# A change to a kernel

A Trainium2 kernel in Tile for eight cores. Each change is traced through the code before it is run; then its result is given, and at the end why.

## The inputs

From the reference program:

~~~python
D_MODEL = 1024
BATCH = 1
SEQ = 256
DEPTH = 2
HEAD_DIM = 64
N_HEADS_A = 4
N_HEADS_B = 4
N_HEADS_C = 4
N_HEADS_D = 4
WA = N_HEADS_A * HEAD_DIM
WB = N_HEADS_B * HEAD_DIM
WC = N_HEADS_C * HEAD_DIM
WD = N_HEADS_D * HEAD_DIM
MIX_WIDTH = WA + WB + WC + WD
DIFF_HALF = HEAD_DIM // 2
Q_BLOCK = 128
MOBA_BLOCK = 256
MOBA_TOPK = 3
DSA_Q_RANK = 128
DSA_KV_RANK = 128
IDX_HEADS = 4
IDX_DIM = 64
DSA_TOPK_MAX = 256
T5_BUCKETS = 32
T5_MAX_DIST = 128
N_BIAS_HEADS = N_HEADS_A + N_HEADS_B + N_HEADS_D
D_FF = 2816
CONV_WIDTH = 3
EPS = 1e-6
NEG = -1e30
SPLIT_SIZES = (WA, WA, WA,
               WB, WB, WB,
               WC, WC, WC, N_HEADS_C, WC,
               DSA_Q_RANK, DSA_KV_RANK, IDX_DIM, IDX_HEADS)
IN_COLS = sum(SPLIT_SIZES)
kernel_name = "hybrid_parallel_heads_diff_moba_fox_dsa_convffn"
_drawn_inputs = setup_float32
def setup_float32(seed: int = 0) -> dict:
    key = jax.random.key(0)
    ks = jax.random.split(key, 20)
    f32 = jnp.float32
    def nrm(k, shape, scale):
        return jax.random.normal(k, shape, f32) * scale
    return {
        "x": nrm(ks[0], (BATCH, SEQ, D_MODEL), 1.0),
        "c": nrm(ks[1], (BATCH, D_MODEL), 1.0),
        "w_ada": nrm(ks[2], (DEPTH, D_MODEL, 6 * D_MODEL), D_MODEL ** -0.5),
        "b_ada": nrm(ks[3], (DEPTH, 6 * D_MODEL), 0.02),
        "norm1_gain": 1.0 + nrm(ks[4], (DEPTH, D_MODEL), 0.02),
        "w_in": nrm(ks[5], (DEPTH, D_MODEL, IN_COLS), D_MODEL ** -0.5),
        "f_bias": 2.0 + nrm(ks[6], (DEPTH, N_HEADS_C), 0.5),
        "diff_lambda": nrm(ks[7], (DEPTH, 4, DIFF_HALF), 0.1),
        "diff_subln_gain": 1.0 + nrm(ks[8], (DEPTH, HEAD_DIM), 0.02),
        "w_dq_up": nrm(ks[9], (DEPTH, DSA_Q_RANK, WD), DSA_Q_RANK ** -0.5),
        "w_didx_q": nrm(ks[10], (DEPTH, DSA_Q_RANK, IDX_HEADS * IDX_DIM), DSA_Q_RANK ** -0.5),
        "w_dkv_up": nrm(ks[11], (DEPTH, DSA_KV_RANK, 2 * WD), DSA_KV_RANK ** -0.5),
        "w_out": nrm(ks[12], (DEPTH, MIX_WIDTH, D_MODEL), MIX_WIDTH ** -0.5),
        "t5_table": nrm(ks[13], (T5_BUCKETS, N_BIAS_HEADS), 0.5),
        "norm2_gain": 1.0 + nrm(ks[14], (DEPTH, D_MODEL), 0.02),
        "w_ffn_up": nrm(ks[15], (DEPTH, D_MODEL, 2 * D_FF), D_MODEL ** -0.5),
        "ffn_conv_w": nrm(ks[16], (DEPTH, CONV_WIDTH, 2 * D_FF), CONV_WIDTH ** -0.5),
        "ffn_conv_b": nrm(ks[17], (DEPTH, 2 * D_FF), 0.02),
        "w_ffn_down": nrm(ks[18], (DEPTH, D_FF, D_MODEL), D_FF ** -0.5),
        "final_gain": 1.0 + nrm(ks[19], (D_MODEL,), 0.02),
    }
def setup_float32(seed=0):
    import zlib
    import numpy as np
    out = dict(_drawn_inputs(seed))
    spreads = {}
    factors = {'norm1_gain': 4.199,
     'diff_lambda': 3.941,
     'diff_subln_gain': 7.942,
     'norm2_gain': 2.919,
     'ffn_conv_b': 3.515,
     'final_gain': 2.887}
    for name, (base, spread) in spreads.items():
        noise = np.random.default_rng([zlib.crc32(name.encode()), seed]).standard_normal(out[name].shape)
        drawn = base * np.exp(spread * noise) if base else spread * noise
        out[name] = __import__('jax').numpy.asarray(drawn.astype(out[name].dtype))
    for name, factor in factors.items():
        out[name] = (out[name] * factor).astype(out[name].dtype)
    return out
def setup_inputs():
    return {k: jnp.asarray(v).astype(jnp.bfloat16) for k, v in setup_float32(0).items()}
~~~

## The kernel

This version passes the check below. Parts that the changes do not touch are left out, as marked.

~~~python
import math
import numpy as np
import ml_dtypes
import concourse.bass as bass
from concourse import mybir
AF = mybir.ActivationFunctionType
ALU = mybir.AluOpType
AX = mybir.AxisListType
bf = mybir.dt.bfloat16
f32 = mybir.dt.float32
hf = mybir.dt.float16
RG = [list(range(8))]
# ... lines 13 to 25 left out
def _consts():
# ... lines 27 to 37 left out
    blob = np.zeros((128, 768), np.float32)
    blob[:, 0:128] = np.eye(128)
    blob[:, 128:256] = np.eye(128)[::-1]
    t = np.arange(128)[:, None]
    k = np.arange(256)[None, :]
    blob[:, 256:512] = (t <= k)
    blob[:, 512:768] = (t + 128 <= k)
    return e.astype(ml_dtypes.bfloat16), blob.astype(ml_dtypes.bfloat16)
def kernel(tc, ins, outs):
    nc = tc.nc
    out = outs[0]
    V, S, T, G = nc.vector, nc.scalar, nc.tensor, nc.gpsimd
    pid = nc.partition_id()
    h = pid // 2
    half = pid % 2
    e_np, blob_np = _consts()
    e_dram = nc.inline_tensor(e_np, name="c_onehot")
    blob_dram = nc.inline_tensor(blob_np, name="c_blob")
    scr = nc.dram_tensor("bias_rows", [4, 512], bf)
# ... lines 57 to 67 stand in the diff
        nc.scalar.dma_start(out=blob[:], in_=blob_dram[:, :])
        ident = blob[:, 0:128]
        flip = blob[:, 128:256]
        tri = blob[:, 256:768].rearrange("p (a k) -> p a k", a=2)
        wada = [P.tile([128, 8, 6, 128], bf, name=f"wada{l}") for l in range(2)]
        ada_src = [ins["w_ada"][l].rearrange("(p k) (j n) -> p k j n", k=8, j=6) for l in range(2)]
        def load_ada(l, j):
            nc.sync.dma_start(out=wada[l][:, :, j, :], in_=ada_src[l][:, :, j, bass.ds(pid * 128, 128)])
        load_ada(0, 0)
        load_ada(0, 1)
# ... lines 78 to 80 left out
        nc.gpsimd.dma_start(out=s1[0:12, :], in_=ins["b_ada"].rearrange("l (j n) -> (l j) n", j=6)[:, bass.ds(pid * 128, 128)])
# ... lines 82 to 84 left out
        wqk, wv, wg, wlat, wki, wdq, wdi, wdkv, wo, wup, wdn = ([None, None] for _ in range(11))
        for l in range(2):
# ... lines 87 to 89 left out
            wlat[l] = P.tile([128, 8, 324], bf, name=f"wlat{l}")
# ... lines 91 to 95 left out
            wup[l] = P.tile([128, 8, 2, 352], bf, name=f"wup{l}")
            wdn[l] = P.tile([128, 3, 1024], bf, name=f"wdn{l}")
        def load_lat(l):
            wi = ins["w_in"][l].rearrange("(k p) n -> p k n", p=128)
            nc.sync.dma_start(out=wlat[l][:], in_=wi[:, :, 2564:2888])
            (S.copy if l else V.tensor_copy)(wki[l][:], wlat[l][:, :, 256:320].unsqueeze(2).to_broadcast([128, 8, 2, 64]))
            nc.sync.dma_start(out=wdi[l][:], in_=ins["w_didx_q"][l])
            nc.sync.dma_start(out=wg[l][:], in_=wi[:, :, bass.ds(2308 + h * 64, 64)])
        def load_in(l):
            wi = ins["w_in"][l].rearrange("(k p) n -> p k n", p=128)
            abc = wi[:, :, 0:2304].rearrange("p k (g t n) -> p k g t n", g=3, t=3)
            for g in range(2):
                for t in range(2):
                    nc.sync.dma_start(out=wqk[l][:, :, t, g, :], in_=abc[:, :, g, t, bass.ds(h * 64, 64)])
            for g in range(3):
                nc.sync.dma_start(out=wv[l][:, :, g * 64:g * 64 + 64], in_=abc[:, :, g, 2, bass.ds(h * 64, 64)])
            for t in range(2):
                nc.sync.dma_start(out=wqk[l][:, :, t, 2, :], in_=abc[:, :, 2, t, bass.ds(h * 64, 64)])
            nc.sync.dma_start(out=wv[l][:, :, 192:193], in_=wi[:, :, bass.ds(2304 + h, 1)])
            nc.sync.dma_start(out=wdq[l][:], in_=ins["w_dq_up"][l][:, bass.ds(h * 64, 64)])
            nc.sync.dma_start(out=wdkv[l][:], in_=ins["w_dkv_up"][l].rearrange("p (a n) -> p a n", a=2)[:, :, bass.ds(h * 64, 64)])
        def load_wo(l):
            ws = ins["w_out"][l].rearrange("(pr tp hh d) n -> tp d pr hh n", pr=2, tp=2, hh=4)
            for tp in range(2):
                for pr in range(2):
                    nc.sync.dma_start(out=wo[l][tp * 64:tp * 64 + 64, pr], in_=ws[tp, :, pr])
        def load_ffn(l):
            wu = ins["w_ffn_up"][l].rearrange("(k p) n -> p k n", p=128)
            for g in range(2):
                nc.sync.dma_start(out=wup[l][:, :, g, :], in_=wu[:, :, bass.ds(g * 2816 + pid * 352, 352)])
            wd = ins["w_ffn_down"][l]
            nc.sync.dma_start(out=wdn[l][:, 0:2, :], in_=wd[0:256, :].rearrange("(a p) n -> p a n", p=128))
            nc.sync.dma_start(out=wdn[l][0:96, 2, :], in_=wd[256:352, :])
        def gate(tile_ap, src):
            V.tensor_copy(tile_ap, src)
        ewin = P.tile([33, 384], bf, name="ewin")
        nc.gpsimd.dma_start(out=ewin[:], in_=e_dram[:, bass.ds(128 - half * 128, 384)])
        tab = P.tile([33, 4], bf, name="tab")
        V.memset(tab[:], 0.0)
        V.memset(tab[32:33, :], 1.0)
        nc.gpsimd.dma_start(out=tab[0:32, 0:3], in_=ins["t5_table"].rearrange("b (g n) -> b g n", g=3)[:, :, bass.ds(h, 1)])
        load_lat(0)
        s2 = P.tile([16, 352], bf, name="s2")
        def load_conv():
            cw = ins["ffn_conv_w"].rearrange("l w n -> (l w) n")
            for g in range(2):
                nc.sync.dma_start(out=s2[8 * g:8 * g + 6, :], in_=cw[:, bass.ds(g * 2816 + pid * 352, 352)])
                nc.sync.dma_start(out=s2[8 * g + 6:8 * g + 8, :], in_=ins["ffn_conv_b"][:, bass.ds(g * 2816 + pid * 352, 352)])
        load_conv()
        epst = P.tile([128, 1], f32, name="epst")
        V.memset(epst[:], EPS)
        ones = P.tile([128, 128], bf, name="ones")
        V.memset(ones[:], 1.0)
        identf = P.tile([128, 128], f32, name="identf")
        V.tensor_copy(identf[:], ident)
        identh = P.tile([128, 128], hf, name="identh")
        V.tensor_copy(identh[:], ident)
        qscl = P.tile([128, 1], f32, name="qscl")
        V.memset(qscl[0:64, :], 32.0 ** -0.5)
        V.memset(qscl[64:128, :], 0.125)
        condf = P.tile([128, 8], f32, name="condf")
        sil0 = S.activation(condf[:], ct[:], AF.Silu)
        def lnexp_table(after):
            with tc.issue_after(after.ins):
                S.preload_act_table_set("natural_log_exp_and_others")
# ... lines 161 to 163 left out
        V.tensor_tensor(out=cond[:, :, 1], in0=condf[:], in1=cond[:, :, 0], op=ALU.subtract)
        pt = bank([128, 17], bf)
        T.transpose(pt[:], s1[:], ident[0:17, 0:17])
        cols = P.tile([128, 17], f32, name="cols")
        V.tensor_copy(cols[:], pt[:])
        pxt = bank([128, 2, 128], bf)
        for a in range(2):
            T.transpose(pxt[:, a, :], xs[:, a, :], ident)
        x = W.tile([128, 2, 128], f32, name="x", bufs=2)
        S.copy(x[:], pxt[:])
        mods = P.tile([128, 12], f32, name="mods")
        def do_mods(l, js):
            pm = bank([128, 6, 2])
            for j in js:
                for k in range(8):
                    T.matmul(pm[:, j, :], lhsT=wada[l][:, k, j, :], rhs=cond[:, k, :], start=k == 0, stop=k == 7)
            a, b = js[0], js[-1] + 1
            V.tensor_tensor(out=mods[:, l * 6 + a:l * 6 + b], in0=pm[:, a:b, 0], in1=cols[:, l * 6 + a:l * 6 + b], op=ALU.add)
            V.tensor_tensor(out=mods[:, l * 6 + a:l * 6 + b], in0=pm[:, a:b, 1], in1=mods[:, l * 6 + a:l * 6 + b], op=ALU.add)
        avec = P.tile([128, 4], f32, name="avec")
        def do_avec(l, n):
            c0 = l * 6 + n * 3 + 1
            V.scalar_tensor_tensor(out=avec[:, 2 * l + n:2 * l + n + 1], in0=mods[:, c0:c0 + 1], scalar=1.0,
                                   in1=cols[:, 12 + 2 * n + l:13 + 2 * n + l], op0=ALU.add, op1=ALU.mult)
        do_mods(0, [0, 1])
        do_avec(0, 0)
        def exchange(x, big, pay):
            sq = W.tile([128, 2, 128], bf, name="sq")
            S.activation(sq[:], x[:], AF.Square)
            pss = bank([128, 2])
            for a in range(2):
                T.matmul(pss[:, a:a + 1], lhsT=sq[:, a, :], rhs=ones[:, 0:1], start=True, stop=True)
            ssl = W.tile([128, 2], f32, name="ssl", bufs=2)
            V.tensor_copy(ssl[:], pss[:])
            ssg = W.tile([128, 8, 2], f32, name="ssg", bufs=2)
            with tc.collective(replica_groups=RG, shared_outs=[big, ssg[:]], sems=2) as cc:
                r1, r2 = cc.sems
                i1 = cc.remote_dma_broadcast_einops(big, pay, remote_sem=r1, repeat="R p f -> S p R f")
                i2 = cc.remote_dma_broadcast_einops(ssg[:], ssl[:], remote_sem=r2, repeat="R p f -> S p R f")
# ... lines 203 to 215 stand in the diff
            rst = W.tile([128, 2], f32, name="rst", bufs=2)
            lnt = W.tile([128, 2], f32, name="lnt")
            S.activation(lnt[:], sst[:], AF.Ln, scale=1.0 / 1024, bias=epst[:])
            S.activation(rst[:], lnt[:], AF.Exp, scale=-0.5)
            return sst, rst
        def rbc_of(sst):
            pb = bank([128, 2, 128])
            for a in range(2):
                T.matmul(pb[:, a, :], lhsT=sst[:, a:a + 1].to_broadcast([128, 128]), rhs=identf[:], start=True, stop=True)
            lnb = W.tile([128, 2, 128], f32, name="lnb")
            S.activation(lnb[:], pb[:], AF.Ln, scale=1.0 / 1024, bias=epst[:])
            rbc = W.tile([128, 2, 128], f32, name="rbc", bufs=2)
            S.activation(rbc[:], lnb[:], AF.Exp, scale=-0.5)
            return rbc
        pe_ = bank([4, 384])
        T.matmul(pe_[:], lhsT=tab[:], rhs=ewin[:], start=True, stop=True)
        rows = P.tile([4, 384], bf, name="rows")
        V.tensor_copy(rows[:], pe_[:])
        nc.sync.dma_start(out=scr[:, 0:384], in_=rows[:])
        bt = P.tile([128, 4, 256], bf, name="bt")
        nc.sync.dma_start(out=bt[:], in_=bass.AP(scr, 0, [[1, 128], [512, 4], [1, 256]]))
        load_in(0)
        fb = P.tile([128, 2], bf, name="fb")
        nc.sync.dma_start(out=fb[:], in_=ins["f_bias"][:, bass.ds(h, 1)].rearrange("l o -> o l").to_broadcast([128, 2]))
        dl = P.tile([128, 2, 4, 32], bf, name="dl")
# ... lines 241 to 247 stand in the diff
            pcv = bank([128, 3, 16], bf)
            for i in range(3):
                n = csz[i]
                T.transpose(pcv[0:n, i, :], s2[:, i * 128:i * 128 + n], ident[0:16, 0:16])
            for i in range(3):
                n = csz[i]
                V.tensor_copy(cvt[0:n, i, :], pcv[0:n, i, :])
        diag = [P.tile([128, 3, 2, 3, 128], hf, name=f"diag{l}") for l in range(2)]
        wsum = P.tile([128, 2, 3, 2], f32, name="wsum")
        def conv_setup(l):
            for i in range(3):
                n = csz[i]
                for g in range(2):
                    for w in range(3):
# ... lines 262 to 270 stand in the diff
            def proj(lhs, m, my):
                p = bank([m, 2, 129] if not my else [m, 129])
                for k in range(8):
                    if my:
                        T.matmul(p[:], lhsT=lhs(k), rhs=yg[:, k, bass.ds(half * 129, 129)], start=k == 0, stop=k == 7)
                    else:
                        T.matmul(p[:], lhsT=lhs(k), rhs=yg[:, k, :], start=k == 0, stop=k == 7)
                return p
            p_ql = proj(lambda k: wlat[l][:, k, 0:128], 128, True)
            sst, rst = rstd_of(ssg)
            rbc = rbc_of(sst)
            if l == 0:
                gate(wo[0][0:1, 0, 0, 0:1], rst[0:1, 0:1])
# ... lines 284 to 288 left out
                load_ffn(0)
                load_ada(1, 0)
                load_ada(1, 1)
            else:
                gate(wo[1][0:1, 0, 0, 0:1], rst[0:1, 0:1])
                load_wo(1)
                for j in range(2, 6):
                    load_ada(1, j)
                load_ffn(1)
# ... lines 298 to 319 stand in the diff
            qi = W.tile([128, 2, 128], hf, name="qi")
            S.copy(qi[:], p_qi[:])
            shb = yg[:, :, 128:129]
            p_bg = bank([128, 68])
            p_gw = bank([128, 68])
            for k in range(8):
                T.matmul(p_bg[:, 64:68], lhsT=shb[:, k].to_broadcast([128, 128]), rhs=wlat[l][:, k, 320:324], start=k == 0, stop=k == 7)
            for k in range(8):
                T.matmul(p_gw[:, 64:68], lhsT=yg[:, k, bass.ds(half * 129, 128)], rhs=wlat[l][:, k, 320:324], start=k == 0, stop=k == 7)
            for k in range(8):
                T.matmul(p_bg[:, 0:64], lhsT=shb[:, k].to_broadcast([128, 128]), rhs=wg[l][:, k, :], start=k == 0, stop=k == 7)
            for k in range(8):
                T.matmul(p_gw[:, 0:64], lhsT=yg[:, k, bass.ds(half * 129, 128)], rhs=wg[l][:, k, :], start=k == 0, stop=k == 7)
            bbg = W.tile([128, 68], f32, name="bbg")
            S.copy(bbg[:], p_bg[:])
            gw = W.tile([128, 68], f32, name="gw")
# ... lines 336 to 342 stand in the diff
                for b in range(2):
                    T.matmul(p_s[b][:, i, :], lhsT=qi[64 * b:64 * b + 64, i, :], rhs=kidx[64 * b:64 * b + 64].rearrange("p a n -> p (a n)"), start=True, stop=True)
            for b in range(2):
                S.activation(rl[b][:], p_s[b][:], AF.Relu, scale=0.125)
            p_kv = proj(lambda k: wlat[l][:, k, 128:256], 128, False)
            sc = bank([128, 256])
            T.matmul(sc[:], lhsT=flip, rhs=bt[:, 3, :], start=True, stop=False)
            for b in range(2):
                for i in range(2):
                    T.matmul(sc[:], lhsT=dg[:, 2 * i + b, :], rhs=rl[b][:, i, :], start=False, stop=b == 1 and i == 1)
            kvl = W.tile([128, 2, 128], hf, name="kvl")
            evac_full(p_kv, 128, kvl[:])
            p_qab = proj(lambda k: wqk[l][:, k, 0, 0:2, :], 128, True)
            p_kab = proj(lambda k: wqk[l][:, k, 1, 0:2, :], 128, False)
            qab = W.tile([128, 128], hf, name="qab")
            evac_my(p_qab, 128, qab[:], qscl[:])
            kab = W.tile([128, 2, 128], hf, name="kab")
            evac_full(p_kab, 128, kab[:])
            p_bb = bank([128, 193])
            for k in range(8):
                T.matmul(p_bb[:], lhsT=shb[:, k].to_broadcast([128, 128]), rhs=wv[l][:, k, 0:193], start=k == 0, stop=k == 7)
            bb = W.tile([128, 193], f32, name="bb")
            S.copy(bb[:], p_bb[:])
            vv = W.tile([128, 2, 192], hf, name="vv")
            fl = W.tile([128, 2], f32, name="fl")
            for a in range(2):
                p_v = bank([128, 193])
                for k in range(8):
# ... lines 371 to 388 stand in the diff
                for m in range(2):
                    dlv = dl[:, m].rearrange("p (a b) n -> p a b n", b=2)
                    V.tensor_tensor(out=prod[:, m], in0=dlv[:, :, 0, :], in1=dlv[:, :, 1, :], op=ALU.mult)
                V.tensor_reduce(out=dots[:], in_=prod[:], axis=AX.X, op=ALU.add)
                edots = P.tile([128, 2, 2], f32, name="edots")
                S.activation(edots[:], dots[:], AF.Exp)
                for m in range(2):
                    li = 0.8 - 0.6 * math.exp(-0.3 * m)
                    V.scalar_tensor_tensor(out=nlam[:, m:m + 1], in0=edots[:, m, 1:2], scalar=-li, in1=edots[:, m, 0:1], op0=ALU.add, op1=ALU.subtract)
                    V.tensor_scalar(out=gsub[:, m], in0=sg_[:, m], scalar1=1.0 - li, scalar2=None, op0=ALU.mult)
            bba = W.tile([128, 64], f32, name="bba")
            V.scalar_tensor_tensor(out=bba[:], in0=bb[:, 0:64], scalar=nlam[:, l:l + 1], in1=bb[:, 0:64], op0=ALU.mult, op1=ALU.add)
            p_qc = proj(lambda k: wqk[l][:, k, 0, 2, :], 64, True)
            p_kc = proj(lambda k: wqk[l][:, k, 1, 2, :], 64, False)
            qc = W.tile([64, 128], hf, name="qc")
            evac_my(p_qc, 64, qc[:], 0.125)
            kc = W.tile([64, 2, 128], hf, name="kc")
            evac_full(p_kc, 64, kc[:])
            sqq = W.tile([128, 384], bf, name="sqq")
            S.activation(sqq[:, 0:128], qlat[:], AF.Square)
            S.activation(sqq[:, 128:384], kvl[:].rearrange("p a n -> p (a n)"), AF.Square)
            p_ln = bank([128, 386])
            T.matmul(p_ln[:, 0:384], lhsT=ones[:], rhs=sqq[:], start=True, stop=True)
            for a in range(2):
                T.matmul(p_ln[:, 384 + a:385 + a], lhsT=sqq[:, 128 + a * 128:256 + a * 128], rhs=ones[:, 0:1], start=True, stop=True)
            lnl = W.tile([128, 386], f32, name="lnl")
            S.activation(lnl[:], p_ln[:], AF.Ln, scale=1.0 / 128, bias=epst[:])
            rll = W.tile([128, 386], f32, name="rll")
            S.activation(rll[:], lnl[:], AF.Exp, scale=-0.5)
# ... lines 418 to 424 left out
            tkb = W.tile([128, 256], bf, name="tkb")
            V.tensor_scalar(out=tkb[:], in0=wa[:], scalar1=REPL, scalar2=NEG, op0=ALU.not_equal, op1=ALU.mult)
            sums = W.tile([128, 5], f32, name="sums")
            nmx = W.tile([128, 5], f32, name="nmx")
            def softmax(i, pl):
                V.tensor_reduce(out=nmx[:, i:i + 1], in_=pl[:], axis=AX.X, op=ALU.max, negate=True)
                p = W.tile([128, 256], hf, name="prob", bufs=3)
                S.activation(p[:], pl[:], AF.Exp, bias=nmx[:, i:i + 1], accum_out=sums[:, i:i + 1])
                return p
            def flat(t):
                return t.rearrange("p a n -> p (a n)")
            def logits(q, k, extra):
                pl = bank([128, 256])
                T.matmul(pl[:], lhsT=q, rhs=k, start=True, stop=False)
                for i, (a, b) in enumerate(extra):
                    T.matmul(pl[:], lhsT=a, rhs=b, start=False, stop=i == len(extra) - 1)
                return pl
            def transp(p):
                pp = bank([128, 2, 128], hf)
                for a in range(2):
                    T.transpose(pp[:, a, :], p[:, a * 128:a * 128 + 128], identh[:])
                t = W.tile([128, 2, 128], hf, name="pT", bufs=3)
                S.copy(t[:], pp[:])
                return t
            def pv(po, i, t, v):
                for a in range(2):
                    T.matmul(po[:, i, :], lhsT=t[:, a, :], rhs=v[:, a, :], start=a == 0, stop=a == 1)
            lA1 = logits(qab[0:32, :], flat(kab[0:32]), [(flip, bt[:, 0, :])])
            lA2 = logits(qab[32:64, :], flat(kab[32:64]), [(flip, bt[:, 0, :])])
            lB = logits(qab[64:128, :], flat(kab[64:128]), [(flip, bt[:, 1, :])])
# ... lines 455 to 461 stand in the diff
            V.scalar_tensor_tensor(out=qd[:], in0=p_qd[:], scalar=0.125, in1=rll[0:64, 0:128], op0=ALU.mult, op1=ALU.mult)
            p_kd = bank([64, 256])
            T.matmul(p_kd[:], lhsT=wdkv[l][:, 0, :], rhs=flat(kvl[:]), start=True, stop=True)
            kd = W.tile([64, 256], hf, name="kd")
            V.tensor_tensor(out=kd[:], in0=p_kd[:], in1=rll[0:64, 128:384], op=ALU.mult)
            p_vd = bank([128, 2, 64])
            for a in range(2):
                T.matmul(p_vd[:, a, :], lhsT=kvl[:, a, :], rhs=wdkv[l][:, 1, :], start=True, stop=True)
# ... lines 470 to 485 stand in the diff
            V.tensor_tensor(out=n2[:], in0=rs[:, 1:2], in1=nlam[:, l:l + 1], op=ALU.mult)
            oa = W.tile([128, 64], f32, name="oa")
            V.scalar_tensor_tensor(out=oa[:], in0=po[:, 1, :], scalar=n2[:], in1=bba[:], op0=ALU.mult, op1=ALU.add)
            V.scalar_tensor_tensor(out=oa[:], in0=po[:, 0, :], scalar=rs[:, 0:1], in1=oa[:], op0=ALU.mult, op1=ALU.add)
            osq = W.tile([128, 64], f32, name="osq")
            ssa = W.tile([128, 1], f32, name="ssa")
            S.activation(osq[:], oa[:], AF.Square, accum_out=ssa[:])
# ... lines 493 to 603 stand in the diff
        fpay = W.tile([128, 2, 128], hf, name="fpay")
        V.tensor_copy(fpay[:], pf[:])
        fg = W.tile([128, 8, 2, 128], hf, name="fg")
        ssg = exchange(x, fg[:].rearrange("p r a n -> p r (a n)"), fpay[:].rearrange("p a n -> p (a n)"))
        sst, rst = rstd_of(ssg)
        for a in range(2):
            o = W.tile([128, 8, 128], bf, name="fo", bufs=2)
            V.tensor_scalar(out=o[:], in0=fg[:, :, a, :], scalar1=rst[:, a:a + 1], scalar2=None, op0=ALU.mult)
            nc.sync.dma_start(out=out[0, a * 128:a * 128 + 128, :], in_=o[:].rearrange("p r n -> p (r n)"))
~~~

## The check

Each version is built for the chip and then run in the instruction-level simulator with its race detector on. The run must end, and the outputs must be finite and agree with the reference within bounds. A version can fail by a data race, a semaphore race, a deadlock, NaN or inf, wrong values, a read of memory that it has not written, or a refusal by the build. The simulator fills memory that was never written with NaN and refuses most reads of bytes that still belong to an earlier tile. Tile gives a tile its slot at its first write; tiles of one tag take their slots in the order in which the code first writes them, while other ready work may be reordered; a deadlock over slots is found when the kernel is built.

## Change 1, to the kernel above

~~~diff
--- before.py
+++ after.py
@@ -57,11 +57,16 @@
     with (
         tc.sbuf_pool(name="cst", bufs=1) as P,
         tc.sbuf_pool(name="wrk", bufs=1) as W,
-        tc.psum_pool(name="ps", bufs=8) as PS,
+        tc.psum_pool(name="ps", bufs=7) as PS,
+        tc.psum_pool(name="pw", bufs=1) as PW,
         tc.manual_schedule(engines={mybir.EngineType.PE, mybir.EngineType.SP}),
     ):
         def bank(shape, dt=f32):
             return PS.tile(shape, dt, name="b", tag="b")
+        idle = PW.tile([128, 512], f32, name="idle")
+        def keep_warm(n):
+            for _ in range(n):
+                T.matmul(idle[:], lhsT=ident, rhs=blob[:, 0:512], start=True, stop=True)
         ct = P.tile([128, 8], bf, name="ct")
         nc.scalar.dma_start(out=ct[:], in_=ins["c"][0].rearrange("(p k) -> p k", k=8))
         blob = P.tile([128, 768], bf, name="blob")
@@ -203,13 +208,24 @@
                 cc.wait_inc(r1, i1, acquire=[big])
                 cc.wait_inc(r2, i2, acquire=[ssg[:]])
             return ssg
-        def send_y(x, l, n):
-            pay = W.tile([128, 2, 129], hf, name="pay", bufs=2)
-            V.tensor_scalar(out=pay[:, :, 0:128], in0=x[:], scalar1=avec[:, 2 * l + n:2 * l + n + 1], scalar2=None, op0=ALU.mult)
+        def put_sh(pay, l, n):
             sh = mods[:, l * 6 + n * 3:l * 6 + n * 3 + 1]
             V.tensor_copy(pay[:, :, 128], sh.to_broadcast([128, 2]))
+        def gather_y(x, pay):
             yg = W.tile([128, 8, 258], hf, name="yg", bufs=2)
             return yg, exchange(x, yg[:], pay[:].rearrange("p a n -> p (a n)"))
+        def prescale(x, gcol, acol):
+            xa = W.tile([128, 2, 128], f32, name="xa")
+            G.tensor_scalar(out=xa[:], in0=x[:], scalar1=acol, scalar2=None, op0=ALU.mult)
+            ga = W.tile([128, 1], f32, name="ga", bufs=2)
+            V.tensor_tensor(out=ga[:], in0=gcol, in1=acol, op=ALU.mult)
+            return xa, ga
+        def residual(pp, x, gcol, xa, ga, dst):
+            pp = pp[:].rearrange("p (a n) -> p a n", a=2)
+            V.scalar_tensor_tensor(out=dst, in0=pp, scalar=ga[:], in1=xa[:], op0=ALU.mult, op1=ALU.add)
+            xn = W.tile([128, 2, 128], f32, name="x", bufs=2)
+            V.scalar_tensor_tensor(out=xn[:], in0=pp, scalar=gcol, in1=x[:], op0=ALU.mult, op1=ALU.add)
+            return xn
         def rstd_of(ssg):
             sst = W.tile([128, 2], f32, name="sst", bufs=2)
             V.tensor_reduce(out=sst[:], in_=ssg[:].rearrange("p r t -> p t r"), axis=AX.X, op=ALU.add)
@@ -241,7 +257,11 @@
         nc.sync.dma_start(out=dl[:].rearrange("p l a n -> p (l a n)"), in_=ins["diff_lambda"].rearrange("l a n -> (l a n)").unsqueeze(0).to_broadcast([128, 256]))
         sg_ = P.tile([128, 2, 64], bf, name="sg_")
         nc.sync.dma_start(out=sg_[:].rearrange("p l n -> p (l n)"), in_=ins["diff_subln_gain"].rearrange("l n -> (l n)").unsqueeze(0).to_broadcast([128, 128]))
-        yg, ssg = send_y(x, 0, 0)
+        pay = W.tile([128, 2, 129], hf, name="pay", bufs=2)
+        V.tensor_scalar(out=pay[:, :, 0:128], in0=x[:], scalar1=avec[:, 0:1], scalar2=None, op0=ALU.mult)
+        put_sh(pay, 0, 0)
+        yg, ssg = gather_y(x, pay)
+        keep_warm(8)
         csz = [128, 128, 96]
         cvt = P.tile([128, 3, 16], f32, name="cvt")
         def conv_cols():
@@ -262,9 +282,6 @@
                         V.tensor_scalar(out=diag[l][0:n, i, g, w, 0:n], in0=ident[0:n, 0:n], scalar1=cvt[0:n, i, 8 * g + 3 * l + w:8 * g + 3 * l + w + 1], scalar2=None, op0=ALU.mult)
                     c0 = 8 * g + 3 * l
                     V.tensor_reduce(out=wsum[0:n, l, i, g:g + 1], in_=cvt[0:n, i, c0:c0 + 3], axis=AX.X, op=ALU.add)
-        conv_cols()
-        conv_setup(0)
-        conv_setup(1)
         gsub = P.tile([128, 2, 64], f32, name="gsub")
         nlam = P.tile([128, 2], f32, name="nlam")
         for l in range(2):
@@ -298,22 +315,29 @@
             rmy = W.tile([128, 1], f32, name="rmy")
             V.tensor_copy(rmy[:], rst[:, bass.ds(half, 1)])
             p_ki = proj(lambda k: wki[l][:, k], 128, False)
-            rbm = W.tile([128, 128], f32, name="rbm")
-            S.copy(rbm[:], rbc[:, bass.ds(half, 1), :].rearrange("p a n -> p (a n)"))
-            def evac_my(p, m, dst, scale):
+            def evac_my(p, m, dst, scale, fast=False):
                 t = W.tile([128, 128], hf, name="ev_my", bufs=3)
-                V.tensor_tensor(out=t[0:m], in0=p[:, 0:128], in1=rbm[0:m], op=ALU.mult)
-                V.tensor_scalar(out=dst, in0=t[0:m], scalar1=p[:, 128:129], scalar2=scale, op0=ALU.add, op1=ALU.mult)
-            def evac_full(p, m, dst):
+                r_ = rbc[0:m, bass.ds(half, 1), :].rearrange("p a n -> p (a n)")
+                V.tensor_tensor(out=t[0:m], in0=p[:, 0:128], in1=r_, op=ALU.mult)
+                if fast:
+                    V.tensor_scalar(out=dst, in0=t[0:m], scalar1=p[:, 128:129], scalar2=scale, op0=ALU.add, op1=ALU.mult)
+                    return
+                b_ = W.tile([128, 1], f32, name="ev_colm", bufs=3)
+                S.activation(b_[0:m], p[:, 128:129], AF.Copy, scale=scale)
+                S.activation(dst, t[0:m], AF.Identity, bias=b_[0:m], scale=scale)
+            def evac_full(p, m, dst, fast=False):
                 t = W.tile([128, 2, 128], hf, name="ev_full", bufs=3)
-                sc_ = W.tile([128, 1], f32, name="ev_col", bufs=3)
-                S.copy(sc_[0:m], p[:, 0, 128:129])
                 V.tensor_tensor(out=t[0:m], in0=p[:, :, 0:128], in1=rbc[0:m], op=ALU.mult)
-                S.activation(dst, t[0:m], AF.Identity, bias=sc_[0:m])
+                if fast:
+                    V.tensor_scalar(out=dst, in0=t[0:m], scalar1=p[:, 0, 128:129], scalar2=None, op0=ALU.add)
+                    return
+                b_ = W.tile([128, 1], f32, name="ev_col", bufs=3)
+                S.copy(b_[0:m], p[:, 0, 128:129])
+                S.activation(dst, t[0:m], AF.Identity, bias=b_[0:m])
             qlat = W.tile([128, 128], hf, name="qlat")
-            evac_my(p_ql, 128, qlat[:], 1.0)
+            evac_my(p_ql, 128, qlat[:], 1.0, fast=True)
             kidx = W.tile([128, 2, 128], hf, name="kidx")
-            evac_full(p_ki, 128, kidx[:])
+            evac_full(p_ki, 128, kidx[:], fast=True)
             p_qi = bank([128, 2, 128])
             for i in range(2):
                 T.matmul(p_qi[:, i, :], lhsT=wdi[l][:, i * 128:i * 128 + 128], rhs=qlat[:], start=True, stop=True)
@@ -336,7 +360,7 @@
             V.scalar_tensor_tensor(out=gw[:], in0=p_gw[:], scalar=rmy[:], in1=bbg[:], op0=ALU.mult, op1=ALU.add)
             dg = W.tile([128, 4, 128], hf, name="dg")
             for i in range(4):
-                V.tensor_scalar(out=dg[:, i, :], in0=identh[:], scalar1=gw[:, 64 + i:65 + i], scalar2=None, op0=ALU.mult)
+                G.tensor_scalar(out=dg[:, i, :], in0=identh[:], scalar1=gw[:, 64 + i:65 + i], scalar2=None, op0=ALU.mult)
             p_s = [bank([128, 2, 256]) for _ in range(2)]
             rl = [W.tile([128, 2, 256], hf, name=f"relu{b}") for b in range(2)]
             for i in range(2):
@@ -371,18 +395,18 @@
                     T.matmul(p_v[:], lhsT=yg[:, k, a * 129:a * 129 + 128], rhs=wv[l][:, k, 0:193], start=k == 0, stop=k == 7)
                 S.activation(vv[:, a, :], p_v[:, 0:192], AF.Copy, scale=rst[:, a:a + 1])
                 V.scalar_tensor_tensor(out=fl[:, a:a + 1], in0=p_v[:, 192:193], scalar=rst[:, a:a + 1], in1=bb[:, 192:193], op0=ALU.mult, op1=ALU.add)
-            V.tensor_scalar(out=fl[:], in0=fl[:], scalar1=fb[:, l:l + 1], scalar2=None, op0=ALU.add)
+            G.tensor_scalar(out=fl[:], in0=fl[:], scalar1=fb[:, l:l + 1], scalar2=None, op0=ALU.add)
             ab = W.tile([128, 2], f32, name="ab")
             S.activation(ab[:], fl[:], AF.Abs)
             S.activation(ab[:], ab[:], AF.Exp, scale=-1.0)
             S.activation(ab[:], ab[:], AF.Ln, bias=1.0)
             nf = W.tile([128, 2], f32, name="nf")
-            V.tensor_scalar(out=nf[:], in0=fl[:], scalar1=-1.0, scalar2=0.0, op0=ALU.mult, op1=ALU.max)
-            V.tensor_tensor(out=nf[:], in0=nf[:], in1=ab[:], op=ALU.add)
+            G.tensor_scalar(out=nf[:], in0=fl[:], scalar1=-1.0, scalar2=0.0, op0=ALU.mult, op1=ALU.max)
+            G.tensor_tensor(out=nf[:], in0=nf[:], in1=ab[:], op=ALU.add)
             nhi = W.tile([128, 2], bf, name="nhi")
-            V.tensor_copy(nhi[:], nf[:])
+            G.tensor_copy(nhi[:], nf[:])
             nlo = W.tile([128, 2], bf, name="nlo")
-            V.tensor_tensor(out=nlo[:], in0=nf[:], in1=nhi[:], op=ALU.subtract)
+            G.tensor_tensor(out=nlo[:], in0=nf[:], in1=nhi[:], op=ALU.subtract)
             if l == 0:
                 prod = P.tile([128, 2, 2, 32], f32, name="prod")
                 dots = P.tile([128, 2, 2], f32, name="dots")
@@ -455,7 +479,6 @@
             prA1 = softmax(0, lA1)
             prA2 = softmax(1, lA2)
             prB = softmax(2, lB)
-            lC = logits(qc[:], flat(kc[:]), [(flip, bt[:, 3, :])] + [(z[:, a:a + 1].to_broadcast([128, 128]), tri[:, a, :]) for z in (nhi, nlo) for a in range(2)])
             p_qd = bank([64, 128])
             T.matmul(p_qd[:], lhsT=wdq[l][:], rhs=qlat[:], start=True, stop=True)
             qd = W.tile([64, 128], hf, name="qd")
@@ -470,16 +493,23 @@
             vd = W.tile([128, 2, 64], hf, name="vd")
             for a in range(2):
                 S.activation(vd[:, a, :], p_vd[:, a, :], AF.Copy, scale=rll[:, 384 + a:385 + a])
+            lC = logits(qc[:], flat(kc[:]), [(flip, bt[:, 3, :])] + [(z[:, a:a + 1].to_broadcast([128, 128]), tri[:, a, :]) for z in (nhi, nlo) for a in range(2)])
             prC = softmax(3, lC)
             sgm = W.tile([128, 64], f32, name="sgm")
             S.activation(sgm[:], gw[:, 0:64], AF.Exp, scale=-1.0)
-            V.tensor_scalar(out=sgm[:], in0=sgm[:], scalar1=1.0, scalar2=None, op0=ALU.add)
-            V.reciprocal(sgm[:], sgm[:])
+            G.tensor_scalar(out=sgm[:], in0=sgm[:], scalar1=1.0, scalar2=None, op0=ALU.add)
+            G.tensor_tensor(out=sgm[:], in0=ones[:, 0:64], in1=sgm[:], op=ALU.divide)
+            tA1, tA2, tB = transp(prA1), transp(prA2), transp(prB)
+            lD = bank([128, 256])
+            T.matmul(lD[:], lhsT=qd[:], rhs=kd[:], start=True, stop=False)
+            T.matmul(lD[:], lhsT=flip, rhs=bt[:, 2, :], start=False, stop=False)
             po = bank([128, 4, 64])
-            pv(po, 0, transp(prA1), vv[:, :, 0:64])
-            pv(po, 1, transp(prA2), vv[:, :, 0:64])
-            pv(po, 2, transp(prB), vv[:, :, 64:128])
-            pv(po, 3, transp(prC), vv[:, :, 128:192])
+            pv(po, 0, tA1, vv[:, :, 0:64])
+            pv(po, 1, tA2, vv[:, :, 0:64])
+            pv(po, 2, tB, vv[:, :, 64:128])
+            tC = transp(prC)
+            keep_warm(1)
+            pv(po, 3, tC, vv[:, :, 128:192])
             rs = W.tile([128, 5], f32, name="rs")
             V.reciprocal(rs[:, 0:4], sums[:, 0:4])
             n2 = W.tile([128, 1], f32, name="n2")
@@ -493,111 +523,136 @@
             S.activation(ssa[:], ssa[:], AF.Ln, scale=1.0 / 64, bias=epst[:])
             S.activation(ssa[:], ssa[:], AF.Exp, scale=-0.5)
             osb = W.tile([128, 4, 64], hf, name="osb")
+            V.scalar_tensor_tensor(out=osb[:, 1, :], in0=po[:, 2, :], scalar=rs[:, 2:3], in1=bb[:, 64:128], op0=ALU.mult, op1=ALU.add)
             V.scalar_tensor_tensor(out=osb[:, 0, :], in0=oa[:], scalar=ssa[:], in1=gsub[:, l], op0=ALU.mult, op1=ALU.mult)
-            V.scalar_tensor_tensor(out=osb[:, 1, :], in0=po[:, 2, :], scalar=rs[:, 2:3], in1=bb[:, 64:128], op0=ALU.mult, op1=ALU.add)
-            oc = W.tile([128, 64], f32, name="oc")
-            V.scalar_tensor_tensor(out=oc[:], in0=po[:, 3, :], scalar=rs[:, 3:4], in1=bb[:, 128:192], op0=ALU.mult, op1=ALU.add)
-            V.tensor_tensor(out=osb[:, 2, :], in0=oc[:], in1=sgm[:], op=ALU.mult)
             opay = W.tile([128, 2, 128], hf, name="opay")
             og = [W.tile([128, 8, 128], hf, name=f"og{pr}") for pr in range(2)]
             def send_o(pr):
                 pt_ = bank([128, 128], hf)
                 T.transpose(pt_[:], osb[:, 2 * pr:2 * pr + 2, :].rearrange("p a n -> p (a n)"), identh[:])
-                V.tensor_copy(opay[:, pr, :], pt_[:])
+                (V.tensor_copy if pr else S.copy)(opay[:, pr, :], pt_[:])
                 with tc.collective(replica_groups=RG, shared_outs=[og[pr][:]], sems=1) as cc:
                     (r1,) = cc.sems
                     i1 = cc.remote_dma_broadcast_einops(og[pr][:], opay[:, pr, :], remote_sem=r1, repeat="R p f -> S p R f")
                     cc.wait_inc(r1, i1, acquire=[og[pr][:]])
+            T.matmul(lD[:], lhsT=ident, rhs=tkb[:], start=False, stop=True)
+            prD = softmax(4, lD)
             send_o(0)
-            lD = logits(qd[:], kd[:], [(flip, bt[:, 2, :]), (ident, tkb[:])])
-            prD = softmax(4, lD)
+            oc = W.tile([128, 64], f32, name="oc")
+            V.scalar_tensor_tensor(out=oc[:], in0=po[:, 3, :], scalar=rs[:, 3:4], in1=bb[:, 128:192], op0=ALU.mult, op1=ALU.add)
+            V.tensor_tensor(out=osb[:, 2, :], in0=oc[:], in1=sgm[:], op=ALU.mult)
+            keep_warm(2)
             tD = transp(prD)
+            keep_warm(1)
             poD = bank([128, 1, 64])
             pv(poD, 0, tD, vd[:])
+            keep_warm(1)
             V.reciprocal(rs[:, 4:5], sums[:, 4:5])
             V.tensor_scalar(out=osb[:, 3, :], in0=poD[:, 0, :], scalar1=rs[:, 4:5], scalar2=None, op0=ALU.mult)
             send_o(1)
             if l == 0:
                 do_mods(0, [2, 3, 4, 5])
                 do_avec(0, 1)
+                conv_cols()
+                conv_setup(0)
             else:
                 do_mods(1, [2, 3, 4, 5])
                 do_avec(1, 1)
+            g1c = mods[:, l * 6 + 2:l * 6 + 3]
+            xa, ga = prescale(x, g1c, avec[:, 2 * l + 1:2 * l + 2])
+            pay = W.tile([128, 2, 129], hf, name="pay", bufs=2)
+            put_sh(pay, l, 1)
+            keep_warm(2)
             pw = bank([128, 256])
             for pr in range(2):
                 for hh in range(4):
                     T.matmul(pw[:], lhsT=wo[l][:, pr, hh, :], rhs=og[pr][:, 2 * hh:2 * hh + 2, :].rearrange("p a n -> p (a n)"),
                              start=pr == 0 and hh == 0, stop=pr == 1 and hh == 3)
-            x1 = W.tile([128, 2, 128], f32, name="x", bufs=2)
-            V.scalar_tensor_tensor(out=x1[:], in0=pw[:].rearrange("p (a n) -> p a n", a=2), scalar=mods[:, l * 6 + 2:l * 6 + 3], in1=x[:], op0=ALU.mult, op1=ALU.add)
-            x = x1
-            yg, ssg = send_y(x, l, 1)
+            x = residual(pw, x, g1c, xa, ga, pay[:, :, 0:128])
+            keep_warm(2)
+            yg, ssg = gather_y(x, pay)
+            keep_warm(5)
             act = W.tile([128, 3, 256], hf, name="act")
-            first = True
-            ptiles = []
-            for i in range(3):
+            def up(i, g):
                 n = csz[i]
-                for g in range(2):
-                    p = bank([n, 2, 129])
-                    for k in range(8):
-                        T.matmul(p[:], lhsT=wup[l][:, k, g, i * 128:i * 128 + n], rhs=yg[:, k, :], start=k == 0, stop=k == 7)
-                    ptiles.append(p)
-                    if first:
-                        sst, rst = rstd_of(ssg)
-                        rbc = rbc_of(sst)
-                        first = False
-                        if l == 0:
-                            gate(wlat[1][0:1, 0, 0:1], rst[0:1, 0:1])
-                            load_lat(1)
-                            load_in(1)
-            us = []
-            cbs = []
-            for i in range(3):
+                p = bank([n, 2, 129])
+                for k in range(8):
+                    T.matmul(p[:], lhsT=wup[l][:, k, g, i * 128:i * 128 + n], rhs=yg[:, k, :], start=k == 0, stop=k == 7)
+                return p
+            def evac_u(p, i, g):
                 n = csz[i]
-                for g in range(2):
-                    p = ptiles[2 * i + g]
-                    u = W.tile([128, 258], hf, name=f"u{g}", bufs=2)
-                    V.tensor_tensor(out=u[0:n, 2:258].rearrange("p (a n) -> p a n", a=2), in0=p[:, :, 0:128], in1=rbc[0:n], op=ALU.mult)
-                    V.tensor_scalar(out=u[0:n, 0:2], in0=p[:, :, 128:129].rearrange("p a o -> p (a o)"), scalar1=-1.0, scalar2=None, op0=ALU.mult)
-                    cb = W.tile([128, 1], f32, name=f"cb{g}{i}")
-                    V.scalar_tensor_tensor(out=cb[0:n], in0=p[:, 0, 128:129], scalar=wsum[0:n, l, i, g:g + 1], in1=cvt[0:n, i, 8 * g + 6 + l:8 * g + 7 + l], op0=ALU.mult, op1=ALU.add)
-                    us.append(u)
-                    cbs.append(cb)
+                u = W.tile([128, 258], hf, name=f"u{g}", bufs=2)
+                V.tensor_tensor(out=u[0:n, 2:258].rearrange("p (a n) -> p a n", a=2), in0=p[:, :, 0:128], in1=rbc[0:n], op=ALU.mult)
+                S.activation(u[0:n, 0:2], p[:, :, 128:129].rearrange("p a o -> p (a o)"), AF.Copy, scale=-1.0)
+                cb = W.tile([128, 1], f32, name=f"cb{g}{i}")
+                V.scalar_tensor_tensor(out=cb[0:n], in0=p[:, 0, 128:129], scalar=wsum[0:n, l, i, g:g + 1], in1=cvt[0:n, i, 8 * g + 6 + l:8 * g + 7 + l], op0=ALU.mult, op1=ALU.add)
+                return u, cb
+            def conv(i, ub):
+                n = csz[i]
                 pc = bank([n, 2, 256])
                 for g in range(2):
                     for w in range(3):
-                        T.matmul(pc[:, g, :], lhsT=diag[l][0:n, i, g, w, 0:n], rhs=us[2 * i + g][0:n, w:w + 256], start=w == 0, stop=w == 2)
+                        T.matmul(pc[:, g, :], lhsT=diag[l][0:n, i, g, w, 0:n], rhs=ub[g][0][0:n, w:w + 256], start=w == 0, stop=w == 2)
                 sl = W.tile([128, 256], hf, name="sl", bufs=2)
-                sil = S.activation(sl[0:n], pc[:, 0, :], AF.Silu, bias=cbs[2 * i][0:n])
-                V.scalar_tensor_tensor(out=act[0:n, i, :], in0=pc[:, 1, :], scalar=cbs[2 * i + 1][0:n], in1=sl[0:n], op0=ALU.add, op1=ALU.mult)
+                r = S.activation(sl[0:n], pc[:, 0, :], AF.Silu, bias=ub[0][1][0:n])
+                V.scalar_tensor_tensor(out=act[0:n, i, :], in0=pc[:, 1, :], scalar=ub[1][1][0:n], in1=sl[0:n], op0=ALU.add, op1=ALU.mult)
+                return r
+            p0 = [up(0, 0)]
+            sst, rst = rstd_of(ssg)
+            rbc = rbc_of(sst)
+            if l == 0:
+                gate(wlat[1][0:1, 0, 0:1], rst[0:1, 0:1])
+                load_lat(1)
+                load_in(1)
+            p0.append(up(0, 1))
+            p1 = [up(1, 0), up(1, 1)]
+            u0 = [evac_u(p0[g], 0, g) for g in range(2)]
+            u1 = [evac_u(p1[g], 1, g) for g in range(2)]
+            p2 = [up(2, 0)]
+            conv(0, u0)
+            p2.append(up(2, 1))
+            u2 = [evac_u(p2[g], 2, g) for g in range(2)]
+            conv(1, u1)
+            pds = [bank([128, 2, 256]) for _ in range(4)]
+            def down(i):
+                n = csz[i]
+                for ss_ in range(8):
+                    T.matmul(pds[ss_ // 2][:, ss_ % 2, :], lhsT=wdn[l][0:n, i, ss_ * 128:ss_ * 128 + 128], rhs=act[0:n, i, :], start=i == 0, stop=i == 2)
+            down(0)
+            sil = conv(2, u2)
             lnexp_table(sil)
+            down(1)
+            down(2)
             fp = W.tile([128, 8, 256], hf, name="fp")
             for s4 in range(4):
-                pd = bank([128, 2, 256])
-                for b in range(2):
-                    ss_ = 2 * s4 + b
-                    for i in range(3):
-                        n = csz[i]
-                        T.matmul(pd[:, b, :], lhsT=wdn[l][0:n, i, ss_ * 128:ss_ * 128 + 128], rhs=act[0:n, i, :], start=i == 0, stop=i == 2)
-                (S.copy if s4 % 2 else V.tensor_copy)(fp[:, 2 * s4:2 * s4 + 2, :], pd[:])
+                (S.copy if s4 % 2 else V.tensor_copy)(fp[:, 2 * s4:2 * s4 + 2, :], pds[s4][:])
             fr = W.tile([128, 8, 256], hf, name="fr")
             with tc.collective(replica_groups=RG, shared_outs=[fr[:]], sems=1) as cc:
                 (r1,) = cc.sems
                 i1 = cc.remote_dma_broadcast_einops(fr[:], fp[:], remote_sem=r1, rearrange="R p S f -> S p R f")
                 cc.wait_inc(r1, i1, acquire=[fr[:]])
+            g2c = mods[:, l * 6 + 5:l * 6 + 6]
             if l == 0:
                 do_mods(1, [0, 1])
                 do_avec(1, 0)
+                conv_setup(1)
+                xa, ga = prescale(x, g2c, avec[:, 2:3])
+                pay = W.tile([128, 2, 129], hf, name="pay", bufs=2)
+                put_sh(pay, 1, 0)
+                dst = pay[:, :, 0:128]
+            else:
+                xa, ga = prescale(x, g2c, cols[:, 16:17])
+                xg = W.tile([128, 2, 128], hf, name="xg")
+                dst = xg[:]
+            keep_warm(6)
             pr_ = bank([128, 256])
             for r in range(8):
                 T.matmul(pr_[:], lhsT=identh[:], rhs=fr[:, r, :], start=r == 0, stop=r == 7)
-            x2 = W.tile([128, 2, 128], f32, name="x", bufs=2)
-            V.scalar_tensor_tensor(out=x2[:], in0=pr_[:].rearrange("p (a n) -> p a n", a=2), scalar=mods[:, l * 6 + 5:l * 6 + 6], in1=x[:], op0=ALU.mult, op1=ALU.add)
-            x = x2
+            x = residual(pr_, x, g2c, xa, ga, dst)
             if l == 0:
-                yg, ssg = send_y(x, 1, 0)
-        xg = W.tile([128, 2, 128], hf, name="xg")
-        V.tensor_scalar(out=xg[:], in0=x[:], scalar1=cols[:, 16:17], scalar2=None, op0=ALU.mult)
+                keep_warm(2)
+                yg, ssg = gather_y(x, pay)
+                keep_warm(5)
         pf = bank([128, 2, 128], hf)
         for a in range(2):
             T.transpose(pf[:, a, :], xg[:, a, :], identh[:])
~~~

### Trace

**1. The diff, hunk by hunk.**
- Pools: tag `b` goes from 8 to 7 banks; pool `pw` adds `idle` [128,512] f32, written by `keep_warm`.
- `send_y` splits into `put_sh`, `gather_y`, `prescale` and `residual`; new tags `xa` and `ga`; `pay` is written directly by `residual`.
- First send: `pay` built inline, then `keep_warm(8)`.
- `conv_cols`, `conv_setup(0)` and `conv_setup(1)` move later.
- `rbm` is removed; `evac_my` and `evac_full` gain `fast`; new tag `ev_colm`.
- `dg`, `fl`, `nf`, `nhi`, `nlo` and `sgm` move to GpSimd.
- `lC` moves down; `lD` opens early and closes after `po`; transposes are hoisted.
- `osb` order changes; `send_o` copies by engine; residuals are re-expressed.
- The FFN is pipelined with `up`, `evac_u`, `conv` and `down`; four `pds` banks are held across the `i` loop.
- The tail uses `residual` with `pay` or `xg`.

**2. Bank total.** Seven `b` slots plus `idle` (512 × 4 = 2048 bytes, one bank) make 8. `keep_warm` uses `lhsT=ident`, `rhs=blob[:, 0:512]`, bf16 already loaded, N = 512. `idle` is written only by TensorE, always with the same 128-row `lhsT=ident`, and never read, so nothing can collide in its bank. This closes.

**3. Seven slots in attention: can PE stall for ever?** Taking first writes in order: p_ql, pb, p_ki, p_qi, p_bg, p_gw, p_s0, then p_s1 in the slot of p_ql, p_kv in pb, sc in p_ki, and p_qab in p_qi. Each freed tile has Vector or Scalar readers that need only earlier PE work. `sc` may live longer, because its readers are in left-out lines (418 to 424), but the other six slots turn over meanwhile. Later: lA1, lA2, lB, p_qd, p_kd, p_vd, lC; the three `transp` banks replace lA1, lA2 and lB after their Exp; lD, po and the bank of `tC` replace p_qd, p_kd and p_vd. The bank of `send_o(0)` takes lC, freed by `softmax(3, lC)`. No printed line makes a release wait for later PE work.

**4. lD held open.** Its start is `T.matmul(lD[:], lhsT=qd[:], rhs=kd[:], start=True, stop=False)`; its end is `rhs=tkb[:], start=False, stop=True`. Between them PE writes `po`, the `transp` bank of `tC` and `idle`. Does one of those starts clear bits of lD? lD owns its bank and the others are different live tiles, so no start falls in that bank. It closes.

**5. GpSimd operands.** `dg` reads `identh` and `gw`; `fl` reads `fb`; `sgm` reads `ones`; `prescale` reads `x` and a column of `avec` or `cols`. All are SBUF tiles, so the ban on PSUM is kept. The pointer `fb` is bf16; the Trainium skill does not say whether GpSimd takes it at that dtype, so a small doubt remains. Each op works within its own partitions, and Tile supplies the semaphores.

**6. Evacuation arithmetic.** Non-fast `evac_my` forms `b_ = scale*p[:,128]`, then `scale*t + b_`, which equals the old (t + p) × scale. For qab, scale is `qscl[:]` [128,1]; for qc it is 0.125 with m = 64. `rbc[0:m, bass.ds(half, 1), :]` gives the row that `rbm` copied. Vector takes one PSUM tensor per op. It closes.

**7. Residual and columns.** The new value pp·(g·a) + x·a equals the old (pp·g + x)·a. For l = 0 n = 1, `avec` column 1 comes from `do_avec(0, 1)` above the read. For the next layer, `avec[:, 2:3]` comes from `do_avec(1, 0)` and `mods` column 6 from `do_mods(1, [0, 1])`, both above. For l = 1 n = 1 the column is 3, from `do_avec(1, 1)`. At the end `cols[:, 16:17]` was written at the start. `pay` and `x` each have two slots, and the third `pay` takes the slot whose exchange is long finished.

**8. Moved conv setup.** `conv_cols` writes `cvt`, and `conv_setup(0)` writes `diag[0]` and `wsum` for l = 0, before the first `up`. `conv_setup(1)` runs at the end of l = 0, before layer 1 reads `diag[1]`. Every byte has its writer first.

**9. FFN slots.** In order: p(0,0), pb, p(0,1), p(1,0), p(1,1), p(2,0), pc0, p(2,1), pc1, pd0 to pd3, pc2. With seven slots, p(2,1), pc1, pd0 to pd3 and pc2 take slots that earlier tiles free. Each is freed by the Ln in `rbc_of`, by `evac_u` or by the `act` write, all of which precede in dependency. `u0` and `u1` have two slots each; `u2` needs conv(0) finished, and conv(0) precedes it on PE. No deadlock.

**10. The `down` accumulation.** The old nest was bank, then half `b`, then `i`: the half's group ran i = 0, 1, 2 and stopped before the other half started. The new one is:

`T.matmul(pds[ss_ // 2][:, ss_ % 2, :], ..., start=i == 0, stop=i == 2)`, called as `down(0)`, `down(1)`, `down(2)`.

Each `pds` tile is [128,2,256] f32: 512 columns, exactly one bank. Are two groups open in one bank at once? In `down(0)`, pds[0]:
- ss_ = 0: start; clears the bank's bits, writes columns 0–255, sets their bits.
- ss_ = 1: start; writes columns 256–511. Its start clears bits first.

The Trainium skill, "PSUM — Partial Sum Buffer", states that a first matmul clears the written-bits over the whole 2 KiB bank in the quadrants it writes, whatever bytes it covers. M is 128, so all four quadrants lose the bits of columns 0–255. The data stays.

**11. Follow it through.** `down(1)`, ss_ = 0, start False: the bits are clear, so the i = 1 product overwrites the i = 0 product and sets the bits. ss_ = 1: the bits are set, so it adds. `down(2)`: both halves add. Final result:
- ss_ = 1: i0 + i1 + i2, right.
- ss_ = 0: i1 + i2 only.

The middle bank (ss_ = 4, 5) and the last (ss_ = 6, 7) do the same. So ss_ = 0, 2, 4, 6 lose 128 of the 352 feed-forward rows on every core, in both layers. `conv(2)` between the calls writes another bank and repairs nothing.

**12. Could the order hide it?** PE is under `manual_schedule`, and matmuls run in program order, so ss_ = 1's start always comes between. The other shared banks differ: `pc`, `po`, `pm`, `p_bg` and `p_gw`, for example, each finish a column group before the next start.

**13. Effect.** `fp[:, 2*s4:2*s4+2, :]` copies the damaged halves and sends them, so the cores with even slices sum partial products missing about a third of the terms. `residual` scales that by the gate and adds it to `x`. The values are finite but far off in half of the model columns before the final norm. The hardware raises no error for this.

**14. Weighing.** Certain on every schedule: the second start in each `pds` bank erases the first half's accumulation. The bf16 scalar on GpSimd is only a slight doubt about a build refusal. Slots, data dependencies and first writes close on the printed lines. The forecast is that the run ends with finite but wrong values.

Verdict before the run: it gives wrong values (chance of passing: 4 in 100).

### Result

The version was refused by the build.

~~~text
AssertionError: tensor_tensor on nc.gpsimd: divide with in0 dt.bfloat16, in1 dt.float32 and out dt.float32 has no Pool-engine datapath: with a floating-point out the Pool engine runs only pow, or add, subtract and mult on floating-point inputs (neuron-cc: NCC_IBIR766 "the Pool engine only supports pow/add/subtract/mult for float TensorTensor", or NCC_IXCG966 / NCC_IXCG083 when in0 is a 32- or 64-bit integer); use nc.vector.tensor_tensor
~~~

## Trying a fix

The message refuses a GpSimd tensor_tensor with divide. Its in0 bf16 is `ones[:, 0:64]`, its in1 and out f32 are `sgm[:]`, so it is `G.tensor_tensor(out=sgm[:], in0=ones[:, 0:64], in1=sgm[:], op=ALU.divide)`, put by the change in place of `V.reciprocal`. With a floating-point out that engine has only pow, add, subtract and mult, so the quotient needs Vector; the other printed GpSimd tensor_tensor ops are mult-free add and subtract. The build stopped before the fault of steps 10 and 11 could show: each `pds` bank gets a second start while its first half is unfinished. A bank needs one start, on its first matmul, and one stop, on its last. That keeps the calls `down(0)` to `down(2)` interleaved, which separate banks could not: eight exceed seven slots.

~~~diff
--- before.py
+++ after.py
@@ -499,5 +499,5 @@
             S.activation(sgm[:], gw[:, 0:64], AF.Exp, scale=-1.0)
             G.tensor_scalar(out=sgm[:], in0=sgm[:], scalar1=1.0, scalar2=None, op0=ALU.add)
-            G.tensor_tensor(out=sgm[:], in0=ones[:, 0:64], in1=sgm[:], op=ALU.divide)
+            V.reciprocal(sgm[:], sgm[:])
             tA1, tA2, tB = transp(prA1), transp(prA2), transp(prB)
             lD = bank([128, 256])
@@ -618,5 +618,5 @@
                 n = csz[i]
                 for ss_ in range(8):
-                    T.matmul(pds[ss_ // 2][:, ss_ % 2, :], lhsT=wdn[l][0:n, i, ss_ * 128:ss_ * 128 + 128], rhs=act[0:n, i, :], start=i == 0, stop=i == 2)
+                    T.matmul(pds[ss_ // 2][:, ss_ % 2, :], lhsT=wdn[l][0:n, i, ss_ * 128:ss_ * 128 + 128], rhs=act[0:n, i, :], start=i == 0 and ss_ % 2 == 0, stop=i == 2 and ss_ % 2 == 1)
             down(0)
             sil = conv(2, u2)
~~~

Vector already ran this reciprocal, so the refusal goes. In each `pds` bank the even half starts and clears the bits; the odd half then finds its bits clear and overwrites, and every later matmul adds, so both halves hold all three products. No tile or slot is added. The main risks are a build check that wants a start for each column range, and a refusal of another moved GpSimd op, such as the bf16 pointer `fb`. Chance of passing: 77 in 100.

The patched version passed the check.

The run confirms that the refusal is gone and that both edits together pass; the patched version was not run on a chip, and no run tested either edit alone. The patch cures the fault and gives up one move to GpSimd.

- "so the quotient needs Vector": the message also lists pow.
- "A bank needs one start [...] and one stop": starts may follow finished groups, as in `p_bg`.

## Why change 1 failed

The deciding rule comes from the message: with a floating-point output, the Pool engine's `tensor_tensor` runs only pow, or add, subtract and mult on floating-point inputs. Divide is outside that list, so the build refuses the instruction whatever its operands hold. The bf16 input is not the reason. Before the change, the reciprocal was a Vector instruction, which this rule does not touch, and the patch makes it one again.

The `start`/`stop` edit in `down` removes a different fault, which this refusal never let a run reach. Its rule is the one of step 10: a start clears the written-bits of the whole bank, the unfinished neighbour's included. The old nest was safe because each half had all three products before the next half started.

On a chip. The build refuses this version, so no program exists and nothing reaches a chip.

The trace in hindsight. Step 5 went wrong. For `sgm` it tested only that the operands are in SBUF and that the op stays in its own partitions. It never asked whether `op=ALU.divide` exists on that engine, although the diff replaces `V.reciprocal` by an op used nowhere else on the printed lines. That odd op called for a doubt that step 14 could have ranked as a build refusal. The doubt that step 5 did raise, the bf16 pointer `fb`, came to nothing: the patched version keeps that line and passed.

Steps 10 to 13 rest on the skill's zero-region rule, and the patched version lacks the second start that they describe. The wrong values forecast for the failing version were never run. Step 14's forecast that the run ends is false, because the build refused the version before any run.

Step 11's "middle bank (ss_ = 4, 5)" is wrong: `pds` has four banks, and the step passes over `pds[1]` with ss_ = 2 and 3, although its list of lost slices, 0, 2, 4 and 6, is complete.

Step 13 confines the damage to half of the model columns. That is only the direct loss: `gather_y` sends layer 0's damaged `x` to every core, so the other columns would change in layer 1 as well.

To carry over. When an elementwise instruction moves from Vector to GpSimd, check its ALU op and dtypes against what the Pool engine runs, besides the memory of its operands. With floating-point output, a Pool `tensor_tensor` divide is refused, while pow is on the list of ops it runs.
